# A change to a kernel

A Trainium2 kernel in raw Bass. Each change is traced through the code before it is run; then its result is given, and at the end why.

## The inputs

From the reference program:

~~~python
D_MODEL = 1024
BATCH = 1
SEQ = 256
DEPTH = 1
D_MIX = D_MODEL
N_HEADS_A = 8
HEAD_DIM_A = 64
DIL_CONFIGS = ((128, 1), (512, 4), (2048, 16))
Q_BLOCK = 128
N_HEADS_B = 8
QK_NOPE = 64
QK_ROPE = 32
V_DIM = 64
Q_LORA = 384
KV_LORA = 256
ROPE_BASE = 10000.0
D_FF = 2816
CONV_WIDTH = 3
EPS = 1e-6
NEG = -1e30
WIDTH_A = N_HEADS_A * HEAD_DIM_A
WIDTH_B = N_HEADS_B * V_DIM
IN_SIZES = (WIDTH_A, WIDTH_A, WIDTH_A, Q_LORA, KV_LORA, QK_ROPE)
D_IN = sum(IN_SIZES)
SPLIT_POINTS = tuple(int(v) for v in np.cumsum(IN_SIZES)[:-1])
DEPTH_2 = 4
N_MIXERS = 3
GRID_W = 64
CONV_WIDTH_2 = 31
NAT_HEADS = 16
NAT_HEAD_DIM = D_MODEL // NAT_HEADS
NAT_MAX_KH = 8
NAT_KW = 16
RET_HEADS = 4
RET_KEY_DIM = D_MODEL // RET_HEADS
RET_VAL_DIM = 2 * RET_KEY_DIM
RET_CHUNK = 128
RET_ROPE_BASE = 10000.0
FFN_DIM = ((8 * D_MODEL // 3 + 127) // 128) * 128
FFN_CONV_WIDTH = 3
N_CONV_LAYERS = (DEPTH_2 + 2) // 3
N_NAT_LAYERS = (DEPTH_2 + 1) // 3
N_RET_LAYERS = DEPTH_2 // 3
def setup_inputs(seed=0):
    out = dict(first_inputs(seed))
    for name, value in second_inputs(seed + 1).items():
        if name != "x":
            out[name + "_2"] = value
    return out
def setup_inputs(seed=0):
    import zlib
    import numpy as np
    out = dict(_drawn_inputs(seed))
    spreads = {}
    factors = {'norm1_g_2': 3.119,
     'norm2_g_2': 2.817,
     'conv_b_in_2': 4.588,
     'conv_ln_g_2': 4.291,
     'conv_ln_b_2': 4.737,
     'nat_q_norm_g_2': 8.0,
     'nat_k_norm_g_2': 8.0,
     'nat_rpb_2': 27.493,
     'ret_gn_g_2': 23.667,
     'ffn_dw_b_2': 2.773}
    for name, (base, spread) in spreads.items():
        noise = np.random.default_rng([zlib.crc32(name.encode()), seed]).standard_normal(out[name].shape)
        drawn = base * np.exp(spread * noise) if base else spread * noise
        out[name] = __import__('jax').numpy.asarray(drawn.astype(out[name].dtype))
    for name, factor in factors.items():
        out[name] = (out[name] * factor).astype(out[name].dtype)
    return out
~~~

## The kernel

This version passes the check below. Parts that the changes do not touch are left out, as marked.

~~~python
import math
import numpy as np
import concourse.bass as bass
from concourse import mybir
from collections import Counter
from contextlib import ExitStack
F32 = mybir.dt.float32
F32R = mybir.dt.float32r
ACT = mybir.ActivationFunctionType
ALU = mybir.AluOpType
AX = mybir.AxisListType
P = 128
S = 256
D = 1024
DT = D // P
CH = 2048
RING = 3
FF = 2816
FT = FF // P
EPS = 1e-6
NEG = -1e30
HA, HDA = 8, 64
HB, NOPE, ROPE = 8, 64, 32
QL, KL = 384, 256
NH, NHD = 16, 64
GW, KW = 64, 16
RH, RKD, RVD = 4, 256, 512
CW = 31
PADC = CW // 2
RET_SUMS = [("mean", 0), ("mean", 1), ("var", 0), ("mean", 2), ("mean", 3), ("var", 1), ("var", 2), ("var", 3)]
PE_TAPS = (11, 11, 11, 11, 11, 11, 14, 14)
ALL_STAGES = ("mix", "ffn0", "conv0", "ffn1", "nat", "ffn2", "ret", "ffn3", "conv1", "ffn4")
def chunk_widths(name):
    if name == "mix":
        return [CH] * 9 + [2 * 3 * P] * 4 + [2 * 2 * P] * 4 + [2 * 256] * 2 + [CH] * 4
    if name.startswith("ffn"):
        return [CH] * (FT + FT // 2)
    if name.startswith("conv"):
        return [CH] * (8 + 4)
    if name == "nat":
        return [CH] * (8 + 4 + 4)
    return [CH] * (8 + 8 + 8 + 8)
def param_layout():
    at, off = {}, 0
    for name, n in (("norm_mix_pre", 8), ("q_lat_norm", 3), ("kv_lat_norm", 2), ("out_norm_a", 4),
                    ("out_norm_b", 4), ("norm_mix_post", 8), ("norm_ffn_pre", 8), ("norm_ffn_post", 8),
                    ("norm1_g_2", 32), ("norm2_g_2", 32), ("conv_b_in_2", 32), ("conv_dw_w_2", 2 * 8 * CW),
                    ("conv_dw_b_2", 16), ("conv_ln_g_2", 16), ("conv_ln_b_2", 16), ("nat_q_norm_g_2", 1),
                    ("nat_k_norm_g_2", 1), ("ret_log2_inv_decay_2", 8), ("ret_gn_g_2", 16),
                    ("ffn_dw", 5 * FT * 2 * 4)):
        at[name] = off
        off += n
    return at, off
def const_layout():
    at, off = {}, 0
    for name, n in (("ident", P), ("ones", P), ("half_ones", P), ("rope_cos", S), ("rope_sin", S),
                    ("rot_cos", S), ("rot_sin", S), ("fwd", 2 * S), ("bwd", 2 * S), ("nat_mask", GW), ("flip", P)):
        at[name] = off
        off += n
    return at, off
def build_constants():
# ... lines 62 to 86 left out
    c[:, at["nat_mask"]:at["nat_mask"] + GW] = np.tile(np.where(inside, 0.0, NEG)[::-1], (2, 1))
    return c
def dilated_bias():
    t, s = np.arange(S)[:, None], np.arange(S)[None, :]
    dist = np.abs(t - s)
    count = np.zeros((S, S))
    for window, r in ((128, 1), (512, 4), (2048, 16)):
        count += (dist % r == 0) & (dist // r <= window // (2 * r))
    log_count = np.where(count > 0, np.log(np.maximum(count, 1)), NEG)
    out = np.empty((P, HA, 2, S), np.float32)
    for h in range(HA):
        slope = 2.0 ** (-8.0 * (h + 1) / HA)
        out[:, h] = (-slope * dist + log_count).reshape(2, P, S).transpose(1, 0, 2)
    return out.reshape(P, -1)
def build_program(nc, wstream, x_in, params_in, consts_in, bias_in, rpb_in, out, stages=ALL_STAGES):
    PA, NP_ = param_layout()
    CA, NC_ = const_layout()
    FIRST = CA["rope_cos"]
# ... lines 105 to 111 left out
    with ExitStack() as ctx:
        def sb(name, shape, dt=F32):
            return ctx.enter_context(nc.sbuf_tensor(name, shape, dt))
        def sem(name):
            return ctx.enter_context(nc.semaphore(name))
# ... lines 117 to 120 left out
        h_hi = sb("h_hi", [P, 16, S], F32R)
        h_lo = sb("h_lo", [P, 16, S], F32R)
        par = sb("par", [P, NP_])
        cst = sb("cst", [P, NC_])
        hn = sb("hn", [P, 2, S])
        sq = sb("sq", [P, 2, 2 * S])
        rs_v = sb("rs_v", [P, 2 * S])
        rs_y = sb("rs_y", [P, 2 * S])
# ... lines 129 to 132 left out
        ARENA = 16896
        arena = sb("arena", [P, ARENA])
        bank = [ctx.enter_context(nc.psum_tensor(f"bank{i}", [P, 512], F32)) for i in range(8)]
# ... lines 136 to 140 left out
        x_loaded, consts_loaded, rpb_loaded, stored = sem("x_loaded"), sem("consts_loaded"), sem("rpb_loaded"), sem("stored")
        hi_done, lo_done, chunk_used = sem("hi_done"), sem("lo_done"), sem("chunk_used")
        x_ready = sem("x_ready")
        sq_done, sum_done, stat_read = sem("sq_done"), sem("sum_done"), sem("stat_read")
        ars_done, newton = sem("ars_done"), sem("newton")
        hn_done, hhi_done, hlo_done = sem("hn_done"), sem("hhi_done"), sem("hlo_done")
# ... lines 147 to 162 left out
        def pe_taps(m):
            return range(CW - PE_TAPS[m], CW)
        def half_bank(m):
            return bank[DOWN0 + m // 2][:, (m % 2) * S:(m % 2 + 1) * S]
        def diag_slot(m, tap):
            return sum(PE_TAPS[:m]) + tap - (CW - PE_TAPS[m])
        def cc(name, n, p0=0, p1=P):
            return cst[p0:p1, CA[name]:CA[name] + n]
        def pcol(name, i=0):
            return par[:, PA[name] + i:PA[name] + i + 1]
        def pair(view, t):
            return view[:, 2 * t:2 * t + 2, :].rearrange("p a b -> p (a b)")
        def halves(view):
            return view.rearrange("p (a b) -> p a b", a=2)
        def region(off, *dims):
            n = int(np.prod(dims))
            assert off + n <= ARENA, (off, n)
            v = arena[:, off:off + n]
            if len(dims) == 2:
                v = v.rearrange("p (a b) -> p a b", a=dims[0])
            return v
# ... lines 184 to 203 left out
        UP = S + 2 * PADC
# ... lines 205 to 213 left out
        def o_ret(h, e):
            return (q_r if e < 2 else k_r)[:, 2 * h + e % 2, :]
        block = ctx.enter_context(nc.Block())
        @block.sync
        def _(sp):
            def load(c):
                if c >= RING:
                    sp.wait_ge(lo_done, c - RING + 1)
                sp.dma_start(raw[:, c % RING, 0:widths[c]], wstream[c, :, 0:widths[c]]).then_inc(raw_full[c % RING], 16)
            sp.dma_start(x[:, :, :], x_in.rearrange("t p s -> p t s")).then_inc(x_loaded, 16)
            sp.dma_start(cst[:, 0:FIRST], consts_in[:, 0:FIRST]).then_inc(consts_loaded, 16)
            sp.dma_start(par[:, :], params_in).then_inc(consts_loaded, 16)
# ... lines 226 to 238 left out
            for c in range(end * RING, n_chunks):
                load(c)
            sp.wait_ge(x_ready, 4 * len(stages))
            sp.dma_start(out.rearrange("t p s -> p t s"), x[:, :, :]).then_inc(stored, 16)
            for s in range(RING):
# ... lines 244 to 246 left out
        def _(pool):
            k = Counter()
            def diagonals(j):
                for m in range(DT):
                    for tap in pe_taps(m):
                        ins = nc.gpsimd.tensor_scalar(diag[:, diag_slot(m, tap), :], cc("ident", P),
                                                      pcol("conv_dw_w_2", (8 * j + m) * CW + tap), None, ALU.mult)
                    ins.then_inc(diag_done, 1)
            def bias_table():
                for h in range(NH):
                    for half in range(2):
                        src = bass.AP(tensor=rpb_in.tensor, offset=rpb_in[h, 5 - half:6 - half, 0:1].offset,
                                      ap=[[1, GW], [P, 6], [1, GW]])
                        dst = t_up[64 * half:64 * half + 64, h * 6 * GW:(h + 1) * 6 * GW]
                        pool.dma_start(dst.rearrange("p (a b) -> p a b", a=6), src).then_inc(rpb_loaded, 16)
                pool.wait_ge(rpb_loaded, 16 * 2 * NH)
                mask = cc("nat_mask", GW).unsqueeze(1).broadcast_to([P, 8, GW])
                for n in range(12):
                    part = t_up[:, n * 512:(n + 1) * 512].rearrange("p (a b) -> p a b", b=GW)
                    nc.gpsimd.tensor_tensor(part, part, mask, ALU.add).then_inc(table_masked, 1)
            pool.wait_ge(consts_loaded, 32)
            pool.wait_ge(tables_loaded, 16)
            for name in stages:
# ... lines 270 to 275 left out
                if name.startswith("conv"):
                    if c0 == 0:
                        diagonals(int(name[4:]))
                    if k["x"]:
                        pool.wait_ge(x_ready, k["x"])
                    nc.gpsimd.memset(u_pad[:, :, 0:PADC], 0.0).then_inc(pad_done, 1)
                    nc.gpsimd.memset(u_pad[:, :, PADC + S:UP], 0.0).then_inc(pad_done, 1)
                if name == "nat" and c0 == 0:
                    bias_table()
                if name == "ret":
                    for c in range(8):
                        dst = (k_r if c % 2 else q_r)[:, 2 * (c // 2):2 * (c // 2) + 2, :]
                        a, b = rot[:, 2 * (c % 2), :], rot[:, 2 * (c % 2) + 1, :]
                        pool.wait_ge(rot_v, k["rot_v"] + 2 * c + 2)
                        nc.gpsimd.tensor_tensor(dst[:, 0, :], a[:, 0:S], b[:, S:2 * S], ALU.subtract).then_inc(rot_p, 1)
                        nc.gpsimd.tensor_tensor(dst[:, 1, :], b[:, 0:S], a[:, S:2 * S], ALU.add).then_inc(rot_p, 1)
                    k["rot_v"] += 16
                after = stages[stages.index(name) + 1:][:1]
                if after and after[0].startswith("conv"):
                    if k["x"]:
                        pool.wait_ge(x_ready, k["x"])
                    diagonals(int(after[0][4:]))
                if after == ("nat",):
                    if k["x"]:
                        pool.wait_ge(x_ready, k["x"])
                    bias_table()
                k["x"] += 4
        @block.scalar
        def _(act):
            k = Counter()
            def split_hi(c, second=False):
                if c >= n_chunks or c in second_chunks and not second:
                    return
                w = widths[c]
                act.wait_ge(raw_full[c % RING], 16 * (c // RING + 1))
                if c >= RING:
                    act.wait_ge(chunk_used, c - RING + 1)
                nc.scalar.activation(w_hi[:, c % RING, 0:w], raw[:, c % RING, 0:w], ACT.Copy).then_inc(hi_done, 1)
            def squares(sources, summed=None):
                for e, (view, width, ready, value) in enumerate(sources):
                    g = k["sq"]
                    act.wait_ge(ready, value)
                    if g >= 2:
                        act.wait_ge(sum_done, k["sum"] - 1 if summed is None else summed + e)
                    nc.scalar.activation(sq[:, g % 2, 0:width], view, ACT.Square).then_inc(sq_done, 1)
                    k["sq"] += 1
                    k["sum"] += 1
            def inv_sqrt(width=S):
                k["stat"] += 1
                act.wait_ge(stat_read, k["stat"])
                nc.scalar.activation(rs_y[:, 0:width], rs_v[:, 0:width], ACT.Abs_reciprocal_sqrt).then_inc(ars_done, 1)
            def split_h(tiles, silu=None):
                for i, t in enumerate(tiles):
                    act.wait_ge(hn_done, k["hn"] + 1)
                    h = hn[:, k["slot"] % 2, :]
                    if silu:
                        nc.scalar.activation(h, h, ACT.Silu, bias=silu(i)).then_inc(silu_done, 1)
                        k["silu"] += 1
                        act.wait_ge(silu_done, k["silu"])
                    nc.scalar.activation(h_hi[:, t, :], h, ACT.Copy).then_inc(hhi_done, 1)
                    k["hn"] += 1
                    k["slot"] += 1
            def evac(c, dst, src, func=ACT.Copy):
                act.wait_ge(chunk_used, c + 1)
                nc.scalar.activation(dst, src, func).then_inc(evac_done, 1)
                k["evac"] += 1
            def x_pairs(a, b):
                return [(pair(x, t), 512) + ((x_ready, k["x"] - 3 + t) if k["x"] else (x_loaded, 16)) for t in range(a, b)]
            def prenorm(c0):
                if c0:
                    split_hi(c0 + 1, second=True)
                squares(x_pairs(0, 4))
                inv_sqrt()
                if c0 == 0:
                    split_hi(0)
                    split_hi(1, second=True)
                split_h(range(DT))
            def y_evac(p_):
                act.wait_ge(pv_done, 2 * p_ + 2)
                nc.scalar.activation(y_att[:, p_ % 8, :], bank[4 + p_ % 2][:, 0:S], ACT.Copy).then_inc(yev_done, 1)
            def attention(between=None):
                g0 = k["heads"]
                for g in range(g0, g0 + 17):
                    if g < g0 + 16:
                        act.wait_ge(biased, 2 * g + 2)
                        if g >= 2:
                            act.wait_ge(scaled, 3 * (g - 2) + 1)
                        for j in range(2):
                            i = 2 * (g % 2) + j
                            view = sc_buf[:, g % 3, j * S:(j + 1) * S]
                            nc.scalar.activation(view, view, ACT.Exp, bias=neg_max[:, i:i + 1],
                                                 accum_out=z_sum[:, i:i + 1]).then_inc(exp_done, 1)
                    if g > g0:
                        act.wait_ge(pt_done, g)
                        if g - 1 >= 2:
                            act.wait_ge(pv_done, g - 2)
                        nc.scalar.activation(pt_buf[:, (g - 1) % 2, :], bank[2 + (g - 1) % 2][:, :], ACT.Copy)\
                                 .then_inc(ptc_done, 1)
                    if g >= g0 + 3 and (g - g0) % 2 == 1:
                        y_evac((g - 3) // 2)
                    if between and g == g0 + 11:
                        between()
                y_evac((g0 + 14) // 2)
                k["heads"] += 16
            def ffn(index, c0):
                T0 = k["ffn"] * FT
                pb = PA["ffn_dw"] + index * FT * 8
                def centre(t, a):
                    act.wait_ge(up_ready, t + (T0 + 1))
                    if not isinstance(t, int) or t >= 2:
                        act.wait_ge(prod_done, t + (T0 - 1))
                    for w in range(2):
                        def tap(n):
                            return par[:, bass.ds(t * 8 + (pb + 4 * w + n), 1)]
                        nc.scalar.activation(lin[:, a, w * S:(w + 1) * S], up_n[:, a, w * S:(w + 1) * S],
                                             ACT.Identity, bias=tap(3), scale=tap(1)).then_inc(lin_done, 1)
                def gelu(t, a):
                    act.wait_ge(taps_done, t * 4 + (4 * T0 + 3))
                    nc.scalar.activation(lin[:, a, 0:S], lin[:, a, 0:S], ACT.Gelu_apprx_tanh).then_inc(gelu_done, 1)
                def loop_split(i, a):
                    c = c0 + 1 + a
                    act.wait_ge(raw_full[c % RING], i * 16 + 16 * (c // RING + 1))
                    act.wait_ge(chunk_used, i * 3 + (c - RING + 1))
                    nc.scalar.activation(w_hi[:, c % RING, :], raw[:, c % RING, :], ACT.Copy).then_inc(hi_done, 1)
                if c0 == 0:
                    act.wait_ge(consts_loaded, 32)
                    split_hi(0)
                split_hi(c0 + 1, second=True)
                for t in range(0, 4, 2):
                    split_h((t, t + 1))
                    squares(x_pairs(t // 2, t // 2 + 1))
                split_h(range(4, DT))
                squares(x_pairs(2, 3))
                split_hi(c0 + 2)
                squares(x_pairs(3, 4))
                inv_sqrt()
                centre(0, 0)
                centre(1, 1)
                split_hi(c0 + 3)
                gelu(0, 0)
                gelu(1, 1)
                with act.Fori(1, FT // 2) as i:
                    loop_split(i, 0)
                    for a in range(2):
                        centre(i * 2 + a, a)
                        loop_split(i, 1 + a)
                        gelu(i * 2 + a, a)
                split_hi(c0 + 34)
                k["ffn"] += 1
            for name in stages:
                c0 = first_chunk[name]
                if name == "nat":
                    def table_part(n):
                        act.wait_ge(flipped, n + 1)
                        nc.scalar.activation(t_n[:, n * 512:(n + 1) * 512], bank[DOWN0 + n % 4][:, :], ACT.Copy)\
                                 .then_inc(table_step, 1)
# ... lines 432 to 458 left out
                        if c < 17:
                            dst = q_b if c < 13 else k_b
                            j = (c - 9) % 4
                            evac(c0 + c, dst[0:64, 2 * j:2 * j + 2, :], halves(src[0:64, :]))
                        else:
                            evac(c0 + c, v_b[:, :, (c - 17) * S:(c - 16) * S], halves(src[:, :]))
                    def y_squares(half):
                        y0 = 4 * half
                        squares([(y_att[:, t:t + 2, :].rearrange("p a b -> p (a b)"), 512, yev_done, t + 2)
                                 for t in (y0, y0 + 2)])
                    attention(between=lambda: y_squares(0))
                    y_squares(1)
                    inv_sqrt()
                    split_hi(c0 + 19)
                    split_h(range(4))
                    inv_sqrt()
                    split_h(range(4, 8))
                    split_hi(c0 + 20)
                    for c in range(19, 23):
                        split_hi(c0 + c + 2)
                        evac(c0 + c, pair(qk_a, c - 19), bank[(c0 + c) % 3][:, :])
                        squares([(pair(qk_a, c - 19), 512, evac_done, k["evac"])])
                    inv_sqrt()
                elif name.startswith("ffn"):
                    ffn(int(name[3:]), c0)
                    if name == "ffn0":
                        for t in range(4):
                            if t < 3:
                                act.wait_ge(sum_ready, t + 1)
                            else:
                                act.wait_ge(chunk_used, c0 + 33)
                            nc.scalar.activation(pair(y_post, t), bank[DOWN0 + t][:, :], ACT.Copy).then_inc(evac_done, 1)
                            k["evac"] += 1
                            if t < 2:
                                squares([(pair(y_post, t), 512, evac_done, k["evac"])])
                        squares([(pair(y_post, t), 512, evac_done, k["evac"] - 3 + t) for t in (2, 3)])
                        inv_sqrt()
                elif name.startswith("conv"):
                    j = int(name[4:])
                    for c in range(8):
                        split_hi(c0 + c + 2)
                        act.wait_ge(chunk_used, c0 + c + 1)
                        if k["gate"] >= 2:
                            act.wait_ge(glu_done, k["gate"] - 1)
                        nc.scalar.activation(c_sg[:, c % 2, :], bank[(c0 + c) % 3][:, S:2 * S], ACT.Sigmoid,
                                             bias=pcol("conv_b_in_2", 16 * j + 8 + c)).then_inc(gate_done, 1)
                        k["gate"] += 1
                    k["sum"] += 8
                    k["stat"] += 1
# ... lines 508 to 513 left out
                elif name == "nat":
# ... lines 515 to 527 left out
                    for t in range(8):
                        act.wait_ge(yev_done, k["heads"] // 2 - 8 + t + 1)
                        nc.scalar.activation(h_hi[:, t, :], y_att[:, t, :], ACT.Copy).then_inc(hhi_done, 1)
                    for c in range(12, 16):
                        split_hi(c0 + c + 2)
                elif name == "ret":
                    nc.scalar.activation(dec[:, 0, :], par[:, PA["ret_log2_inv_decay_2"]:PA["ret_log2_inv_decay_2"] + 8],
                                         ACT.Exp, scale=-math.log(2.0)).then_inc(dec_a, 1)
                    act.wait_ge(dec_v, 1)
                    nc.scalar.activation(dec[:, 2, :], dec[:, 1, :], ACT.Ln).then_inc(dec_a, 1)
                    for c in range(8):
# ... lines 539 to 546 left out
                    def decays(h):
                        act.wait_ge(mask_v, 2 * h + 2)
                        nc.scalar.activation(d_r[:, h % 2, :], d_r[:, h % 2, :], ACT.Exp).then_inc(mask_a, 1)
                    def head_out(h):
                        for e in range(2):
                            act.wait_ge(ret_out, 2 * h + e + 1)
                            nc.scalar.activation((q_r, k_r)[e][:, 2 * h:2 * h + 2, :],
                                                 halves(bank[3 + 2 * (h % 2) + e][:, :]), ACT.Copy).then_inc(evac_done, 1)
                            k["evac"] += 1
                    def head_squares(h):
                        squares([((q_r, k_r)[e][:, 2 * h:2 * h + 2, :].rearrange("p a b -> p (a b)"), 512, centred,
                                  centred0 + 2 * h + 1 + e) for e in range(2)],
                                sum0 + 2 * RET_SUMS.index(("var", h - 1)) + 1 if h else sum0)
                    def head_norm(h, between=None):
                        inv_sqrt()
                        split_h(range(4 * h, 4 * h + 3))
                        if between:
                            between()
                        split_h([4 * h + 3])
# ... lines 566 to 590 left out
        def _(dve):
            k = Counter()
            slot_free = [0, 0]
            def split_lo(c, second=False):
                if c >= n_chunks or c in second_chunks and not second:
                    return
                w, s = widths[c], c % RING
                dve.wait_ge(hi_done, c + 1)
                nc.vector.tensor_tensor(w_lo[:, s, 0:w], raw[:, s, 0:w], w_hi[:, s, 0:w].bitcast(F32), ALU.subtract)\
                         .then_inc(lo_done, 1)
            def root(n_sums, scale, width=S):
                k["sum"] += n_sums
                k["stat"] += 1
                v, y, t = rs_v[:, 0:width], rs_y[:, 0:width], rs_t[:, 0:width]
                dve.wait_ge(sum_done, k["sum"])
                if k["newton"]:
                    dve.wait_ge(newton, k["newton"])
                nc.vector.tensor_scalar(v, stat[:, 0:width], scale, EPS, ALU.mult, ALU.add).then_inc(stat_read, 1)
                k["ars"] += 1
                dve.wait_ge(ars_done, k["ars"])
                nc.vector.tensor_tensor(t, y, y, ALU.mult).then_inc(newton, 1)
                dve.wait_ge(newton, k["newton"] + 1)
                nc.vector.scalar_tensor_tensor(t, t, -0.5, v, ALU.mult, ALU.mult).then_inc(newton, 1)
                dve.wait_ge(newton, k["newton"] + 2)
                nc.vector.scalar_tensor_tensor(y, t, 1.5, y, ALU.add, ALU.mult).then_inc(newton, 1)
                k["newton"] += 3
                dve.wait_ge(newton, k["newton"])
            def normalize(sources, times=None, by_root=True):
                def lo(i):
                    slot, n_hhi, n_lo, t = pending[i]
                    dve.wait_ge(hhi_done, n_hhi)
                    nc.vector.tensor_tensor(h_lo[:, t, :], hn[:, slot, :], h_hi[:, t, :].bitcast(F32), ALU.subtract)\
                             .then_inc(hlo_done, 1)
                pending = []
                for i, (view, gain, t) in enumerate(sources):
                    slot = k["slot"] % 2
                    if slot_free[slot]:
                        dve.wait_ge(hlo_done, slot_free[slot])
                    if by_root:
                        first = nc.vector.scalar_tensor_tensor(hn[:, slot, :], view, gain, rs_y[:, 0:S], ALU.mult, ALU.mult)
                    else:
                        first = nc.vector.tensor_scalar(hn[:, slot, :], view, gain, None, ALU.mult)
                    if times:
                        first.then_inc(gated, 1)
                        k["gated"] += 1
                        dve.wait_ge(gated, k["gated"])
                        nc.vector.tensor_tensor(hn[:, slot, :], hn[:, slot, :], times(i), ALU.mult).then_inc(hn_done, 1)
                    else:
                        first.then_inc(hn_done, 1)
                    k["hhi"] += 1
                    k["hlo"] += 1
                    k["slot"] += 1
                    slot_free[slot] = k["hlo"]
                    pending.append((slot, k["hhi"], k["hlo"], t))
                    if i >= 1:
                        lo(i - 1)
                lo(len(pending) - 1)
            def prenorm(gain, c0):
                root(4, 1.0 / D)
                if c0 == 0:
                    split_lo(0)
                normalize([(x[:, t, :], gain(t), t) for t in range(DT)])
                split_lo(c0 + 1, second=True)
            def residual(c, t, src):
                dve.wait_ge(chunk_used, c + 1)
                nc.vector.tensor_tensor(pair(x, t), pair(x, t), src, ALU.add).then_inc(x_ready, 1)
            def residual_sums(c):
                for t in range(4):
                    if t < 3:
                        dve.wait_ge(sum_ready, k["whole"] + t + 1)
                    else:
                        dve.wait_ge(chunk_used, c + 1)
                    nc.vector.tensor_tensor(pair(x, t), pair(x, t), bank[DOWN0 + t][:, :], ALU.add).then_inc(x_ready, 1)
                k["whole"] += 3
            def post(y, gain):
                root(4, 1.0 / D)
                for t in range(DT + 1):
                    if t < DT:
                        nc.vector.scalar_tensor_tensor(y[:, t, :], y[:, t, :], gain(t), rs_y[:, 0:S], ALU.mult, ALU.mult)\
                                 .then_inc(post_step, 1)
                        k["post"] += 1
                    if t >= 1:
                        dve.wait_ge(post_step, k["post"] - (1 if t < DT else 0))
                        ins = nc.vector.tensor_tensor(x[:, t - 1, :], x[:, t - 1, :], y[:, t - 1, :], ALU.add)
                        if t % 2 == 0:
                            ins.then_inc(x_ready, 1)
            def attention(scale_of, bias_of):
                g0 = k["heads"]
# ... lines 679 to 713 left out
            def ffn(index, c0, gain):
                T0 = k["ffn"] * FT
                pb = PA["ffn_dw"] + index * FT * 8
                def up_norm(t, a, bank_, used):
                    dve.wait_ge(chunk_used, used)
                    if not isinstance(t, int) or t >= 2:
                        dve.wait_ge(taps_done, t * 4 + (4 * T0 - 4))
                    nc.vector.tensor_tensor(halves(up_n[:, a, :]), halves(bank[bank_][:, :]),
                                            rs_y[:, 0:S].unsqueeze(1).broadcast_to([P, 2, S]), ALU.mult).then_inc(up_ready, 1)
                def taps(t, a):
                    for n in range(4):
                        w = n % 2
                        src, dst = up_n[:, a, w * S:(w + 1) * S], lin[:, a, w * S:(w + 1) * S]
                        if n < 2:
                            dve.wait_ge(lin_done, t * 2 + (2 * T0 + 2))
                            o, i_, tap = dst[:, 1:S], src[:, 0:S - 1], 0
                        else:
                            dve.wait_ge(taps_done, t * 4 + (4 * T0 + n - 1))
                            o, i_, tap = dst[:, 0:S - 1], src[:, 1:S], 2
                        nc.vector.scalar_tensor_tensor(o, i_, par[:, bass.ds(t * 8 + (pb + 4 * w + tap), 1)], o,
                                                       ALU.mult, ALU.add).then_inc(taps_done, 1)
                def gated_value(t, a):
                    dve.wait_ge(gelu_done, t + (T0 + 1))
                    dve.wait_ge(taps_done, t * 4 + (4 * T0 + 4))
                    if not isinstance(t, int) or t >= 2:
                        dve.wait_ge(ulo_done, t + (T0 - 1))
                    nc.vector.tensor_tensor(u32[:, a, :], lin[:, a, 0:S], lin[:, a, S:2 * S], ALU.mult).then_inc(prod_done, 1)
                def parts(t, a, d_used):
                    dve.wait_ge(prod_done, t + (T0 + 1))
                    dve.wait_ge(chunk_used, d_used)
                    nc.vector.tensor_copy(h_hi[:, 8 + a, :], u32[:, a, :]).then_inc(uhi_done, 1)
                    dve.wait_ge(uhi_done, t + (T0 + 1))
                    nc.vector.tensor_tensor(h_lo[:, 8 + a, :], u32[:, a, :], h_hi[:, 8 + a, :].bitcast(F32), ALU.subtract)\
                             .then_inc(ulo_done, 1)
                def loop_split(i, a):
                    c = c0 + 1 + a
                    dve.wait_ge(hi_done, i * 3 + (c + 1))
                    nc.vector.tensor_tensor(w_lo[:, c % RING, :], raw[:, c % RING, :], w_hi[:, c % RING, :].bitcast(F32),
                                            ALU.subtract).then_inc(lo_done, 1)
                if k["x"]:
                    dve.wait_ge(x_ready, k["x"])
                else:
                    split_lo(0)
                normalize([(x[:, t, :], gain(t), t) for t in range(DT)], by_root=False)
                split_lo(c0 + 1, second=True)
                split_lo(c0 + 2)
                root(4, 1.0 / D)
                up_norm(0, 0, c0 % 3, c0 + 1)
                up_norm(1, 1, (c0 + 1) % 3, c0 + 2)
                taps(0, 0)
                taps(1, 1)
                split_lo(c0 + 3)
                gated_value(0, 0)
                def two_tiles(i):
                    used = i * 3 + (c0 - 1)
                    parts(i * 2 + (-2), 0, used)
                    if not isinstance(i, int):
                        loop_split(i, -1)
                    loop_split(i, 0)
                    up_norm(i * 2, 0, (c0 + 2) % 3, i * 3 + c0)
                    gated_value(i * 2 + (-1), 1)
                    parts(i * 2 + (-1), 1, used)
                    taps(i * 2, 0)
                    up_norm(i * 2 + 1, 1, (c0 + 3) % 3, i * 3 + (c0 + 1))
                    loop_split(i, 1)
                    gated_value(i * 2, 0)
                    taps(i * 2 + 1, 1)
                two_tiles(1)
# ... lines 782 to 789 left out
            dve.wait_ge(consts_loaded, 32)
            dve.wait_ge(x_loaded, 16)
            for name in stages:
                c0 = first_chunk[name]
# ... lines 794 to 851 left out
                elif name.startswith("conv"):
# ... lines 853 to 858 left out
                    def glu(c):
                        split_lo(c0 + c + 2)
                        k["gate"] += 1
                        dve.wait_ge(gate_done, k["gate"])
                        nc.vector.scalar_tensor_tensor(u_pad[:, c, PADC:PADC + S], bank[(c0 + c) % 3][:, 0:S],
                                                       pcol("conv_b_in_2", 16 * j + c), c_sg[:, c % 2, :], ALU.add, ALU.mult)\
                                 .then_inc(glu_done, 1)
                        k["glu"] += 1
# ... lines 867 to 898 left out
                    for m in range(8):
                        nc.vector.tensor_tensor(c_acc[:, m, :], c_acc[:, m, :], rs_t[:, 0:S], ALU.subtract).then_inc(centred, 1)
                    k["centred"] += 8
                    root(4, 1.0 / D)
# ... lines 903 to 906 left out
                elif name == "nat":
# ... lines 908 to 919 left out
                    for t in range(8):
                        k["hhi"] += 1
                        k["hlo"] += 1
                        dve.wait_ge(hhi_done, k["hhi"])
                        nc.vector.tensor_tensor(h_lo[:, t, :], y_att[:, t, :], h_hi[:, t, :].bitcast(F32), ALU.subtract)\
                                 .then_inc(hlo_done, 1)
                    for c in range(12, 16):
                        split_lo(c0 + c + 2)
                        residual(c0 + c, c - 12, bank[(c0 + c) % 3][:, :])
                elif name == "ret":
                    prenorm(lambda t: pcol("norm1_g_2", 16 + t), c0)
                    P_, W_, L_, D_, R_, E_, M_, G_ = (dec[:, n, :] for n in range(8))
# ... lines 932 to 946 left out
                    dve.wait_ge(dec_v, 8)
                    nc.vector.tensor_tensor(G_, M_, E_, ALU.subtract).then_inc(dec_v, 1)
                    cos2 = cc("rot_cos", S).unsqueeze(1).broadcast_to([P, 2, S])
                    sin2 = cc("rot_sin", S).unsqueeze(1).broadcast_to([P, 2, S])
# ... lines 951 to 976 left out
                    def centre(h):
                        k["sum"] += 2
                        dve.wait_ge(sum_done, k["sum"])
                        dve.wait_ge(newton, k["newton"])
                        if h:
                            dve.wait_ge(centred, k["centred"] + 2 * h)
                        nc.vector.tensor_scalar(rs_t[:, 0:S], bank[2][:, 0:S], 1.0 / RVD, None, ALU.mult).then_inc(mean_read, 1)
                        dve.wait_ge(mean_read, h + 1)
                        for e in range(2):
                            o = (q_r, k_r)[e][:, 2 * h:2 * h + 2, :]
                            nc.vector.tensor_tensor(o, o, rs_t[:, 0:S].unsqueeze(1).broadcast_to([P, 2, S]), ALU.subtract)\
                                     .then_inc(centred, 1)
                    def head_norm(h):
                        root(2, 1.0 / RVD)
                        normalize([(o_ret(h, e), pcol("ret_gn_g_2", 4 * h + e), 4 * h + e) for e in range(4)],
                                  times=lambda i: g_r[:, 4 * h + i, :])
# ... lines 993 to 1014 left out
        def _(pe):
            k = Counter()
            ones, half_ones, ident = cc("ones", P), cc("half_ones", P), cc("ident", P)
            def product(dst, w_parts, x_parts, start, stop, **kw):
                nc.tensor.matmul(dst, w_parts[0], x_parts[0], start=start, stop=False, **kw)
                nc.tensor.matmul(dst, w_parts[1], x_parts[0], start=False, stop=False, **kw)
                return nc.tensor.matmul(dst, w_parts[0], x_parts[1], start=False, stop=stop, **kw)
            def weights(c, at, n=P):
                s = c % RING
                return w_hi[:, s, at:at + n], w_lo[:, s, at:at + n]
            def h_parts(t, a=0, n=S):
                return h_hi[:, t, a:a + n], h_lo[:, t, a:a + n]
            def feature_chunk(c, h0=0, n_k=8, n_m=2, wait_h=None, free=None, between=None):
# ... lines 1028 to 1033 left out
                for m, t in steps:
                    if wait_h is not None and m == 0:
                        pe.wait_ge(hlo_done, wait_h + t + 1)
                    last = product(bank[c % 3][:, m * S:(m + 1) * S], weights(c, (m * n_k + t) * P), h_parts(h0 + t),
                                   (m, t) == (0, 0), t == n_k - 1, skip_group_check=True)
# ... lines 1039 to 1041 left out
            def token_chunk(c, h0=0, n_k=8, free=None):
# ... lines 1043 to 1053 left out
                last.then_inc(chunk_used, 1)
            def sums(sources, matrix=None, width=S, start=True, stop=True):
                if k["stat"] and start:
                    pe.wait_ge(stat_read, k["stat"])
                matrix = ones if matrix is None else matrix
                n = len(sources)
                for i, (views, ready, value) in enumerate(sources):
                    pe.wait_ge(ready, value)
                    for v, view in enumerate(views):
                        last = nc.tensor.matmul(stat[:, 0:width], matrix, view, start=start and i == 0 and v == 0,
                                                stop=stop and i == n - 1 and v == len(views) - 1)
                    last.then_inc(sum_done, 1)
                k["stat"] += stop
            def sum_squares(widths_, matrix=None, start=True, stop=True):
                for_sum = []
                for w in widths_:
                    g = k["sq"]
                    k["sq"] += 1
                    if matrix is None:
                        views = [sq[:, g % 2, a:a + S] for a in range(0, w, S)]
                    else:
                        views = [sq[:, g % 2, 0:w]]
                    for_sum.append((views, sq_done, g + 1))
                sums(for_sum, matrix, S if matrix is None else widths_[0], start, stop)
            def down_chunk(c, slot_c, h0, first=False, last_=False, wait_h=()):
                pe.wait_ge(lo_done, c + 1)
                for m in range(8):
                    for a in range(2):
                        if m == 0 and wait_h:
                            pe.wait_ge(hlo_done, wait_h[a])
                        last = product(bank[DOWN0 + m // 2][:, (m % 2) * S:(m % 2 + 1) * S],
                                       weights(slot_c, a * D + m * P), h_parts(h0 + a),
                                       first and a == 0 and m % 2 == 0, last_ and a == 1, skip_group_check=True)
                    if last_ and m in (1, 3, 5):
                        last.then_inc(sum_ready, 1)
                last.then_inc(chunk_used, 1)
            def attention(scores, values, between=None):
                g0 = k["heads"]
                def score(g):
                    if g >= 2:
                        pe.wait_ge(biased, 2 * (g - 2) + 1)
                    for j in range(2):
                        q, key = scores(g - g0, j)
                        last = nc.tensor.matmul(bank[g % 2][:, j * S:(j + 1) * S], q, key, start=True, stop=True)
                    last.then_inc(score_done, 1)
                def transpose(g):
                    pe.wait_ge(scaled, 3 * g + 3)
                    if g >= 2:
                        pe.wait_ge(ptc_done, g - 1)
                    for kt in range(2):
                        for j in range(2):
                            last = nc.tensor.transpose(bank[2 + g % 2][:, kt * S + j * P:kt * S + (j + 1) * P],
                                                       sc_buf[:, g % 3, j * S + kt * P:j * S + (kt + 1) * P], ident)
                    last.then_inc(pt_done, 1)
                def value(g):
                    p_, side = g // 2, g % 2
                    pe.wait_ge(ptc_done, g + 1)
                    if side == 0 and p_ >= 2:
                        pe.wait_ge(yev_done, p_ - 1)
                    for kt in range(2):
                        last = nc.tensor.matmul(bank[4 + p_ % 2][64 * side:64 * side + 64, 0:S], values(g - g0, kt),
                                                pt_buf[:, g % 2, kt * S:(kt + 1) * S], start=kt == 0, stop=kt == 1)
                    last.then_inc(pv_done, 1)
# ... lines 1117 to 1127 left out
                k["heads"] += 16
            def ffn(c0):
                T0 = k["ffn"] * FT
                def up(t, c, slot_c):
                    pe.wait_ge(lo_done, c + 1)
                    if not isinstance(t, int) or t >= 3:
                        pe.wait_ge(up_ready, t + (T0 - 1))
                    for m in range(2):
                        for kt in range(8):
                            last = product(bank[slot_c % 3][:, m * S:(m + 1) * S], weights(slot_c, (8 * m + kt) * P),
                                           h_parts(kt), kt == 0, kt == 7)
                    last.then_inc(chunk_used, 1)
                def down(i, c, slot_c, first=False, last_=False):
                    pe.wait_ge(ulo_done, i * 2 + (T0 + 2))
                    down_chunk(c, slot_c, 8, first, last_)
                feature_chunk(c0, wait_h=k["hlo"], between=lambda: sum_squares([512] * 2, stop=False))
                sum_squares([512] * 2, start=False)
                up(1, c0 + 1, c0 + 1)
                up(2, c0 + 2, c0 + 2)
                up(3, c0 + 3, c0 + 3)
                down(0, c0 + 4, c0 + 4, first=True)
                with pe.Fori(2, FT // 2) as i:
                    for a in range(2):
                        up(i * 2 + a, i * 3 + (c0 - 1 + a), c0 + 2 + a)
                    down(i - 1, i * 3 + (c0 + 1), c0 + 4)
                down(FT // 2 - 1, c0 + 32, c0 + 32, last_=True)
                k["hlo"] += 8
                k["ffn"] += 1
            pe.wait_ge(consts_loaded, 32)
            for name in stages:
# ... lines 1158 to 1161 left out
                if name == "mix":
                    for c in range(9):
# ... lines 1164 to 1166 left out
                        else:
                            feature_chunk(c0 + c, wait_h=k["hlo"] if c == 0 else None, free=free)
                        if c == 2:
                            sum_squares([512, S])
# ... lines 1171 to 1186 left out
                    def mix_scores(h, j):
                        if h < HA:
                            r = slice(64 * (h % 2), 64 * (h % 2) + 64)
                            return qk_a[r, h // 2, j * P:(j + 1) * P], qk_a[r, 4 + h // 2, :]
                        if (h, j) == (HA, 0):
                            pe.wait_ge(rope_step, 15)
                        h -= HA
                        return q_b[0:96, h, j * P:(j + 1) * P], k_b[0:96, h, :]
# ... lines 1195 to 1197 left out
                    for c in range(19, 23):
                        feature_chunk(c0 + c, wait_h=k["hlo"] if c == 19 else None,
                                      free=(evac_done, k["evac"] + 1) if c == 22 else None)
                    k["hlo"] += 8
# ... lines 1202 to 1208 left out
                elif name.startswith("conv"):
                    def tap_products(p_):
                        pe.wait_ge(glu_done, k["glu"] + 2 * p_ + 2)
                        for m in (2 * p_, 2 * p_ + 1):
                            pe.wait_ge(diag_done, k["diag"] + m + 1)
                            for tap in pe_taps(m):
                                last = nc.tensor.matmul(half_bank(m), diag[:, diag_slot(m, tap), :], u_pad[:, m, tap:tap + S],
                                                        start=tap == CW - PE_TAPS[m], stop=tap == CW - 1)
                        last.then_inc(pe_taps_done, 1)
                    if k["x"]:
                        pe.wait_ge(x_ready, k["x"])
                    for c in range(8):
                        feature_chunk(c0 + c, wait_h=k["hlo"] if c == 0 else None,
# ... lines 1222 to 1237 left out
                    def flip(n):
                        pe.wait_ge(table_masked, n + 1)
                        if n >= 4:
                            pe.wait_ge(table_step, n - 3)
                        nc.tensor.matmul(bank[DOWN0 + n % 4][:, :], cc("flip", P), t_up[:, n * 512:(n + 1) * 512],
                                         start=True, stop=True).then_inc(flipped, 1)
# ... lines 1244 to 1259 left out
                    def nat_scores(h, j):
                        r = slice(64 * (h % 2), 64 * (h % 2) + 64)
                        return qk_n[r, h // 2, j * P:(j + 1) * P], qk_n[r, 8 + h // 2, :]
# ... lines 1263 to 1283 left out
                    def score(h):
                        if h >= 2:
                            pe.wait_ge(prob_done, h - 1)
                        for jt in range(2):
                            for d in range(2):
                                last = nc.tensor.matmul(bank[h % 2][:, jt * S:(jt + 1) * S],
                                                        k_r[:, 2 * h + d, jt * P:(jt + 1) * P], q_r[:, 2 * h + d, :],
                                                        start=d == 0, stop=d == 1)
                        last.then_inc(score_done, 1)
                    def output(h):
                        pe.wait_ge(prob_done, h + 1)
                        if h >= 2:
                            pe.wait_ge(evac_done, k["evac"] + 2 * (h - 2) + 2)
                        for e in range(4):
                            for jt in range(2):
                                last = nc.tensor.matmul(bank[3 + 2 * (h % 2) + e // 2][:, (e % 2) * S:(e % 2 + 1) * S],
                                                        v_r[:, jt, h * RVD + e * P:h * RVD + (e + 1) * P],
                                                        p_r[:, h % 2, jt * S:(jt + 1) * S], start=jt == 0, stop=jt == 1)
                            if e % 2:
                                last.then_inc(ret_out, 1)
                    def mean(h):
                        if h:
                            pe.wait_ge(mean_read, h)
                        for e in range(2):
                            pe.wait_ge(evac_done, k["evac"] + 2 * h + e + 1)
                            for n in range(2):
                                last = nc.tensor.matmul(bank[2][:, 0:S], ones, o_ret(h, 2 * e + n), start=e + n == 0, stop=e + n == 2)
                            last.then_inc(sum_done, 1)
                    def var(h):
                        sum_squares([512] * 2)
                    def project(n):
                        down_chunk(c0 + 24 + n, c0 + 24 + n, 2 * n, n == 0, n == 7, [k["hlo"] + 2 * n + 1, k["hlo"] + 2 * n + 2])
# ... lines 1316 to 1341 left out
def split_columns(w, cols):
    return w[:, cols].reshape(w.shape[0] // P, P, len(cols)).transpose(1, 0, 2)
# ... lines 1344 to 1347 left out
    def put(*blocks):
        nonlocal at
        flat = np.concatenate([b.reshape(P, -1) for b in blocks], 1)
        out[at, :, :flat.shape[1]] = flat
        at += 1
    def tiles(w, *cols):
        put(*[split_columns(w, c) for c in cols])
    def span(a0, n=P):
        return np.arange(a0, a0 + n)
    def columns(w, n_chunks):
        for c in range(n_chunks):
            tiles(w, span(2 * c * P), span((2 * c + 1) * P))
# ... lines 1360 to 1420 left out
def pack_params(a):
    at, n = param_layout()
    out = np.zeros((P, n), np.float32)
    def put(name, v):
        v = v.reshape(-1, P).T
        out[:, at[name]:at[name] + v.shape[1]] = v
# ... lines 1427 to 1431 left out
    for name in ("nat_q_norm_g_2", "nat_k_norm_g_2"):
        put(name, np.tile(a[name], (1, 2)))
# ... lines 1434 to 1440 left out
def lay_out(inputs, stages=ALL_STAGES):
    a = {name: np.asarray(v) for name, v in inputs.items()}
    rpb = np.zeros((NH, 15, P), np.float32)
    rpb[:, :, GW - KW:GW + KW - 1] = a["nat_rpb_2"][0]
    return {
        "wstream": pack_weights(a, stages),
        "x_in": np.ascontiguousarray(a["x"][0].T.reshape(DT, P, S)),
        "params": pack_params(a),
        "consts": build_constants(),
        "dilated_bias": dilated_bias(),
        "rpb": rpb,
    }
def declare(nc, arrays, stages=ALL_STAGES):
    args = [nc.dram_tensor(name, v.shape, F32, kind="ExternalInput").ap() for name, v in arrays.items()]
    args.append(nc.dram_tensor("x_out", (DT, P, S), F32, kind="ExternalOutput").ap())
    build_program(nc, *args, stages=stages)
def kernel(**inputs):
    import concourse.bacc as bacc
    from concourse.bass_utils import run_bass_kernel_spmd
    arrays = lay_out(inputs)
    nc = bacc.Bacc("TRN2", target_bir_lowering=False, num_devices=1)
    declare(nc, arrays)
    r = run_bass_kernel_spmd(nc, [arrays], core_ids=[0])
    return np.ascontiguousarray(r.results[0]["x_out"].reshape(1, D, S).transpose(0, 2, 1))
~~~

## The check

Each version is built for the chip and then run in the instruction-level simulator with its race detector on. The run must end, and the outputs must be finite and agree with the reference within bounds. A version can fail by a data race, a semaphore race, a deadlock, NaN or inf, wrong values, a read of memory that it has not written, or a refusal by the build. The simulator fills memory that was never written with NaN and refuses most reads of bytes that still belong to an earlier tile.

## Change 1, to the kernel above

~~~diff
--- before.py
+++ after.py
@@ -377,9 +377,16 @@
                         between()
                 y_evac((g0 + 14) // 2)
                 k["heads"] += 16
-            def ffn(index, c0):
+            def ffn(index, c0, gain):
                 T0 = k["ffn"] * FT
                 pb = PA["ffn_dw"] + index * FT * 8
+                def scaled_hi(tiles):
+                    for t in tiles:
+                        if k["x"]:
+                            act.wait_ge(x_ready, k["x"] - 3 + t // 2)
+                        else:
+                            act.wait_ge(x_loaded, 16)
+                        nc.scalar.activation(h_hi[:, t, :], x[:, t, :], ACT.Identity, scale=gain(t)).then_inc(hhi_done, 1)
                 def centre(t, a):
                     act.wait_ge(up_ready, t + (T0 + 1))
                     if not isinstance(t, int) or t >= 2:
@@ -402,9 +409,9 @@
                     split_hi(0)
                 split_hi(c0 + 1, second=True)
                 for t in range(0, 4, 2):
-                    split_h((t, t + 1))
+                    scaled_hi((t, t + 1))
                     squares(x_pairs(t // 2, t // 2 + 1))
-                split_h(range(4, DT))
+                scaled_hi(range(4, DT))
                 squares(x_pairs(2, 3))
                 split_hi(c0 + 2)
                 squares(x_pairs(3, 4))
@@ -480,7 +487,8 @@
                         squares([(pair(qk_a, c - 19), 512, evac_done, k["evac"])])
                     inv_sqrt()
                 elif name.startswith("ffn"):
-                    ffn(int(name[3:]), c0)
+                    n = int(name[3:])
+                    ffn(n, c0, (lambda t: pcol("norm_ffn_pre", t)) if n == 0 else (lambda t: pcol("norm2_g_2", 8 * (n - 1) + t)))
                     if name == "ffn0":
                         for t in range(4):
                             if t < 3:
@@ -615,7 +623,7 @@
                 nc.vector.scalar_tensor_tensor(y, t, 1.5, y, ALU.add, ALU.mult).then_inc(newton, 1)
                 k["newton"] += 3
                 dve.wait_ge(newton, k["newton"])
-            def normalize(sources, times=None, by_root=True):
+            def normalize(sources, times=None):
                 def lo(i):
                     slot, n_hhi, n_lo, t = pending[i]
                     dve.wait_ge(hhi_done, n_hhi)
@@ -626,10 +634,7 @@
                     slot = k["slot"] % 2
                     if slot_free[slot]:
                         dve.wait_ge(hlo_done, slot_free[slot])
-                    if by_root:
-                        first = nc.vector.scalar_tensor_tensor(hn[:, slot, :], view, gain, rs_y[:, 0:S], ALU.mult, ALU.mult)
-                    else:
-                        first = nc.vector.tensor_scalar(hn[:, slot, :], view, gain, None, ALU.mult)
+                    first = nc.vector.scalar_tensor_tensor(hn[:, slot, :], view, gain, rs_y[:, 0:S], ALU.mult, ALU.mult)
                     if times:
                         first.then_inc(gated, 1)
                         k["gated"] += 1
@@ -754,7 +759,12 @@
                     dve.wait_ge(x_ready, k["x"])
                 else:
                     split_lo(0)
-                normalize([(x[:, t, :], gain(t), t) for t in range(DT)], by_root=False)
+                for t in range(DT):
+                    k["hhi"] += 1
+                    k["hlo"] += 1
+                    dve.wait_ge(hhi_done, k["hhi"])
+                    nc.vector.scalar_tensor_tensor(h_lo[:, t, :], x[:, t, :], gain(t), h_hi[:, t, :].bitcast(F32),
+                                                   ALU.mult, ALU.subtract).then_inc(hlo_done, 1)
                 split_lo(c0 + 1, second=True)
                 split_lo(c0 + 2)
                 root(4, 1.0 / D)
~~~

### Trace

1. The hunks in order.
- ACT `ffn` gains `gain` and `scaled_hi`: reads `x[:, t, :]` and a `par` column, writes `h_hi[:, t, :]`, waits on `x_ready` or `x_loaded`, increments `hhi_done`.
- Both `split_h` calls in ACT `ffn` become `scaled_hi`. `hn`, `hn_done` and the ACT counts `k["hn"]`, `k["slot"]` drop out of this phase.
- The ACT call site builds the gain lambda from `norm_ffn_pre` or `norm2_g_2`.
- DVE `normalize` loses `by_root`.
- DVE `ffn` replaces its `normalize` call by eight `scalar_tensor_tensor` instructions from `x`, `gain(t)` and `h_hi` into `h_lo`, waiting on `hhi_done` and incrementing `hlo_done`.

2. Operands. ACT computes `func(scale * in + bias)` with a per-partition scale, and `centre` already uses `ACT.Identity` with a `par` column. The output is F32R `h_hi`, the same target type as the old Copy. On DVE, x times gain minus `h_hi` has two SBUF tensor inputs, all spanning 128 partitions from 0. The values are the intended split: hi is rounded x·g, lo is x·g − hi. Legal, and numerically sound apart from ordering.

3. Are the columns right and loaded? `norm2_g_2` has 32 columns; n = 1..4 gives 8(n−1)+t from 0 to 31. `norm_ffn_pre` has 8. When `c0 == 0`, `act.wait_ge(consts_loaded, 32)` stands before the reads. Otherwise `x_ready` comes from DVE, which itself passed `dve.wait_ge(consts_loaded, 32)`. Closed.

4. Counters. Old: 8 `hn_done`, 8 `hhi_done`, 8 `hlo_done` per ffn. New: no `hn_done`, and ACT's `k["hn"]` does not move, so the next `split_h` waits for the matching value. ACT and DVE `k["slot"]` both stay put, so slot parity agrees. `hhi_done` and `hlo_done` still rise by 8, and DVE counts both; PE's `k["hlo"] += 8` agrees. `slot_free` keeps an older `hlo_done` value, namely that of the slot's last real use, which still covers the last read of that `hn` slot. No semaphore loses its match.

5. Deadlock? ACT needs only `x_ready` values that the previous stage produces, then increments `hhi_done`; DVE follows, then PE's `feature_chunk` with `hlo_done`. ACT issues all eight `hhi_done` before `squares(x_pairs(2, 3))`, which may wait for PE sums. DVE's eight instructions therefore never wait behind those sums. No cycle appears in the printed lines.

6. Waits that left with the removed block. The old `split_h` waited `hn_done, k["hn"] + 1`. That increment came from DVE's `normalize`, which ran after `dve.wait_ge(x_ready, k["x"])`, the full count of 4 for the previous stage. So every old ACT write of `h_hi` followed all four residual additions. The new wait is `k["x"] - 3 + t // 2`: for t = 0, 1 the first residual only, for t = 2, 3 the second, for t = 4, 5 the third, for t = 6, 7 the fourth. Can PE still be reading `h_hi[:, 0:6, :]` when only the first to third residual is done?

7. Before ffn0: `mix`. `x_ready` comes from `post`, which starts with `root(4, ...)` and so needs the sums of all evacuated output pairs. Pair 3's evacuation waits for its chunk. All reads of `h_hi` by chunks 19–22 are then over. Safe for this stage.

8. Before ffn3: `ret`. `residual_sums` ticks from `sum_ready` inside the final `down_chunk`. That chunk has n = 7 and reads h tiles 14 and 15; projects 0 to 3 read tiles 0 to 7, earlier in PE order, and MATMULs complete in program order. No overlap with tiles 0–5.

9. Before ffn2: `nat`. Call its first chunk N, so ffn2's c0 is N+16 (`[CH] * (8 + 4 + 4)`). ACT fills `h_hi[:, t, :]` for t in 0..7 from `y_att`, and DVE fills `h_lo` likewise. The output chunks are N+12..N+15, and DVE runs `residual(c0 + c, c - 12, bank[(c0 + c) % 3][:, :])`, each of which waits `chunk_used, c + 1` for its own chunk. Each chunk gives one 512-wide pair, two output tiles of 256 tokens, and a contraction over D = 1024 takes all eight h tiles. The PE calls here are in lines left out, and `feature_chunk` is partly left out, but its default `h0=0, n_k=8` and these eight written tiles fit only that reading. So chunk N+15 reads `h_hi[:, 0..7, :]` once for each m.

10. The ACT side at that point. The last ACT items in nat are `split_hi(N+14)` to `split_hi(N+17)`. `split_hi(N+16)` waits `chunk_used >= N+14`. `split_hi(N+17)`, there or as `split_hi(c0 + 1, second=True)`, waits `chunk_used >= N+17−3+1 = N+15`, so chunks through N+14 are finished. Chunk N+15 would need `chunk_used >= N+16`. ACT then meets `scaled_hi((0, 1))` with `x_ready >= k["x"] - 3`, the tick of pair 0 after chunk N+12. It writes `h_hi[:, 0, :]` and `h_hi[:, 1, :]`.

11. Does something else hold it back? `raw_full` for N+17 depends on `lo_done >= N+15`, which says nothing of PE finishing chunk N+15. The next `split_hi(c0 + 2)` would wait `chunk_used >= N+16`, but it is issued after all the `scaled_hi` calls. `squares(x_pairs(0, 1))` waits on the first tick too, and `x_pairs(1, 2)` on the second. The fourth tick, the only one tied to chunk N+15, is first awaited at t = 6. So ACT's writes of tiles 0–5 and PE's reads of the same bytes in chunk N+15 are unordered. Engines run independently and synchronise only through semaphores, as the Trainium skill's overview states.

12. Is the timing likely? Chunk N+15 is 48 fp32 matmuls, a long stretch on PE, while ACT needs only chunk N+14 finished and old ticks. The write can land in its middle, and the m = 1 steps would then read x·g instead of the attention output.

13. Remaining: DVE's `h_lo` write follows `dve.wait_ge(x_ready, k["x"])`, so `h_lo` is ordered. Conv before ffn1 and ffn4 has its output lines left out; if it projects from tiles 0–7 with residuals per chunk, the same gap recurs there, earlier in time.

14. Weighing: counters, operands and values close. The lost full `x_ready` wait leaves a write-after-read on `h_hi` between ACT and PE at the last projection chunk before ffn2, and probably at ffn1. The race detector is forecast to report it before any value comparison.

Verdict before the run: it fails with a data race (chance of passing: 6 in 100).

### Result

The version failed with a data race.

~~~text
RaceCondition: Single-core race (core 0)
WRITE(h_hi) without proper synchronization with prior op READ(h_hi) which is PE instruction #3173, but this WRITE is only synchronized with PE instructions through #3171.
Prior Instruction I-8246 :  PE Matmult out=[dt.float32@bank1_set:[[512, 128], [1, 256]]] in=[dt.float32r@h_hi_set:[[4096, 128], [1, 256]], dt.float32r@w_lo_set+2048:[[6144, 128], [1, 128]]] start_tensor_calc=False stop_tensor_calc=False tile_size=(128, 128) tile_position=(0, 0) 
Current Instruction I-1075 : ACT Activation wait:S[x_ready]>=9 out=[dt.float32r@h_hi_set:[[4096, 128], [1, 256]]] in=[dt.float32@x_set:[[2048, 128], [1, 256]], 0, dt.float32@par_set+77:[[1591, 128], [1, 1]], 0] func=ActivationFunctionType.Identity  update:S[hhi_done]++1
~~~

## Trying a fix

Step 13 found this fault, by the mechanism of steps 6 and 11: `par_set+77` is `norm2_g_2` column 0, so the write belongs to ffn1, where `x_ready` >= 9 is 12 - 3. The repair awaits the full count; one line in `scaled_hi` also covers ffn2 and ffn4.

~~~diff
--- before.py
+++ after.py
@@ -384,5 +384,5 @@
                     for t in tiles:
                         if k["x"]:
-                            act.wait_ge(x_ready, k["x"] - 3 + t // 2)
+                            act.wait_ge(x_ready, k["x"])
                         else:
                             act.wait_ge(x_loaded, 16)
~~~

Every `h_hi` write in `scaled_hi` now follows all four residual ticks, the last of which follows the last projection chunk, as the old path through `hn_done` did. DVE already awaited the same count before its first `ffn` instruction, so no new cycle is expected. Counters stay unchanged. The remaining risk is a second race or a deadlock through left-out lines that the first report hid, which looks small. Chance of passing: 90 in 100.

The patched version passed the check.

The run confirms that the full wait removes the reported pair; the patched version was not run on a chip. The patch cures the fault and keeps the change's direct write. It gives up overlap of `scaled_hi` with later residuals, which steps 7 and 8 found safe before ffn0 and ffn3. In the forecast, "the last of which follows the last projection chunk" guesses, for conv, at left-out lines. No second place shows.

## Why change 1 failed

Before the change, ACT waited on `hn_done`, which DVE raised only after `dve.wait_ge(x_ready, k["x"])`, so the last residual protected `h_hi`. A buffer may be overwritten only after its last reader has finished. That rule comes from the code and the Trainium skill's overview: engines run in parallel, and unsynchronised access to the same memory is a real hazard. A chip is exposed too (not run): the m = 1 products could read x·gain.

The trace in hindsight. Step 6 decided it, by listing the full `x_ready` wait that left with `hn_done`; steps 10 and 11 gave the write-after-read. The main place was not the one reported: step 14 sets the gap "before ffn2, and probably at ffn1", and the report came from ffn1. Step 12 says "48 fp32 matmuls"; the count 2 × 8 × 3 holds, but the message shows float32r operands. Step 9 has each tile of `h_hi` read "once for each m", but `product` uses `x_parts[0]` in two matmuls for each m. Step 13's "earlier in time" fits ffn1 only, since ffn4 comes after ffn2. Steps 7, 8, 9 and 13 leaned on unprinted calls. The result bears out step 13's doubt: conv0's output chunk likely reads `h_hi` tile 0. The ffn2 case, the trace's main site, was not reported by the failing run. The wait in the patched version covers it as well, and that version passed.

To carry over. When a change takes away another engine's later signal that used to release a buffer's write, list what that signal had waited for, here all four `x_ready` ticks. Check that some wait ahead of that write still follows the last reader of the overwritten buffer, and not only the producer of the new input.
